# A change to a kernel

A Trainium2 kernel in raw Bass for eight cores. Each change is traced through the code before it is run; then its result is given, and at the end why.

## The inputs

From the reference program:

~~~python
D_MODEL = 1024
BATCH = 16
SEQ = 2048
DEPTH = 1
RW_HEADS = 8
RW_HEAD_DIM = 64
RW_DIM = RW_HEADS * RW_HEAD_DIM
W_LORA = 64
A_LORA = 64
G_LORA = 128
GN_EPS = 64e-5
MLA_HEADS = 8
QK_NOPE = 64
QK_ROPE = 32
V_HEAD = 64
Q_LORA = 384
KV_LORA = 256
ROPE_THETA = 10000.0
Q_BLOCK = 128
N_GROUPS = 4
EXPERTS_PER_GROUP = 8
N_EXPERTS = N_GROUPS * EXPERTS_PER_GROUP
TOP_K = 2
D_EXPERT = 256
EXPERT_BLOCK = 256
NORM_EPS = 1e-6
RW_COLS = 3 * RW_DIM + W_LORA + A_LORA + G_LORA
MLA_COLS = Q_LORA + KV_LORA + QK_ROPE
GATE_COLS = 2 * D_MODEL
IN_COLS = RW_COLS + MLA_COLS + GATE_COLS
def setup_inputs(seed: int = 0) -> dict:
    key = jax.random.key(seed)
    ks = jax.random.split(key, 32)
    f32 = jnp.float32
    def nrm(k, shape, scale):
        return jax.random.normal(k, shape, f32) * scale
    L, D = DEPTH, D_MODEL
    x = jax.random.normal(ks[0], (BATCH, SEQ, D), f32)
    offsets = jax.random.randint(ks[1], (BATCH, 1), 0, 1024, dtype=jnp.int32)
    positions = offsets + jnp.arange(SEQ, dtype=jnp.int32)[None, :]
    return {
        "x": x,
        "positions": positions,
        "mix_norm_g": 1.0 + nrm(ks[2], (L, D), 0.02),
        "w_in": nrm(ks[3], (L, D, IN_COLS), D ** -0.5),
        "rw_mu": jax.random.uniform(ks[4], (L, RW_COLS), f32),
        "rw_w0": jax.random.uniform(ks[5], (L, RW_DIM), f32, -6.0, -1.0),
        "rw_w_up": nrm(ks[6], (L, W_LORA, RW_DIM), 0.1 * W_LORA ** -0.5),
        "rw_a0": nrm(ks[7], (L, RW_DIM), 0.1),
        "rw_a_up": nrm(ks[8], (L, A_LORA, RW_DIM), 0.5 * A_LORA ** -0.5),
        "rw_g_up": nrm(ks[9], (L, G_LORA, RW_DIM), G_LORA ** -0.5),
        "rw_k_k": 0.85 + nrm(ks[10], (L, RW_DIM), 0.02),
        "rw_k_a": 1.0 + nrm(ks[11], (L, RW_DIM), 0.02),
        "rw_r_k": nrm(ks[12], (L, RW_HEADS, RW_HEAD_DIM), 0.1),
        "rw_gn_w": 1.0 + nrm(ks[13], (L, RW_DIM), 0.02),
        "rw_gn_b": nrm(ks[14], (L, RW_DIM), 0.02),
        "mla_g_qa": 1.0 + nrm(ks[15], (L, Q_LORA), 0.02),
        "mla_w_q_up": nrm(ks[16], (L, Q_LORA, MLA_HEADS * (QK_NOPE + QK_ROPE)), Q_LORA ** -0.5),
        "mla_g_kva": 1.0 + nrm(ks[17], (L, KV_LORA), 0.02),
        "mla_w_kv_up": nrm(ks[18], (L, KV_LORA, MLA_HEADS * (QK_NOPE + V_HEAD)), KV_LORA ** -0.5),
        "w_branch_rw": nrm(ks[19], (L, RW_DIM, D), RW_DIM ** -0.5),
        "w_branch_mla": nrm(ks[20], (L, MLA_HEADS * V_HEAD, D), (MLA_HEADS * V_HEAD) ** -0.5),
        "w_out": nrm(ks[21], (L, D, D), D ** -0.5),
        "ffn_norm_g": 1.0 + nrm(ks[22], (L, D), 0.02),
        "moe_w_group": nrm(ks[23], (L, D, N_GROUPS), D ** -0.5),
        "moe_b_group": nrm(ks[24], (L, N_GROUPS), 0.01),
        "moe_w_router": nrm(ks[25], (L, D, N_EXPERTS), D ** -0.5),
        "moe_b_router": nrm(ks[26], (L, N_EXPERTS), 0.01),
        "moe_w_gu": nrm(ks[27], (L, N_EXPERTS, D, 2 * D_EXPERT), D ** -0.5),
        "moe_w_down": nrm(ks[28], (L, N_EXPERTS, D_EXPERT, D), D_EXPERT ** -0.5),
        "final_norm_g": 1.0 + nrm(ks[29], (D,), 0.02),
    }
~~~

## The kernel

This version passes the check below. Parts that the changes do not touch are left out, as marked.

~~~python
import math
import numpy as np
import concourse.bass as bass
import concourse.mybir as mybir
from concourse.bass_utils import run_bass_kernel_spmd
from contextlib import ExitStack
F32 = mybir.dt.float32
BF16 = mybir.dt.bfloat16
I32 = mybir.dt.int32
ALU = mybir.AluOpType
AF = mybir.ActivationFunctionType
AX = mybir.AxisListType
NB = 2
T = 2048
D = 1024
# ... lines 16 to 24 left out
CAP = T * NB
# ... lines 26 to 28 left out
NXG = 6
ATT_SCALE = 1.0 / math.sqrt(96.0)
LOGW_C = -math.exp(-0.5)
def _consts():
# ... lines 33 to 62 left out
    c["ecap"] = np.tile((np.arange(32, dtype=np.float32) * CAP)[None, :], (128, 1))
# ... lines 64 to 147 left out
    def inc(self, name, *steps):
        return self._step(name, 1, steps)
    def dma(self, name, *steps):
        return self._step(name, 16, steps)
    def at(self, *step):
        if step in self.value:
            name, v = self.value[step]
        else:
            name, v = self.known.get(step, ("unknown", 1))
        return self._get(name), v
# ... lines 158 to 161 left out
    def take(self, key):
        self.place[key] = len(self.order)
        self.order.append(key)
        return self.bank(key)
    def bank(self, key):
        return self.banks[self.place[key] % len(self.banks)]
# ... lines 168 to 170 left out
class Mem:
    def __init__(self, nc, tag, lo, hi):
        self.nc, self.tag, self.at, self.hi = nc, tag, lo, hi
    def new(self, name, cols, dt):
        size = cols * (2 if dt == BF16 else 4)
        t = self.nc.alloc_sbuf_tensor_at(f"{self.tag}_{name}", [128, cols], dt, offset=self.at)
        self.at += (size + 31) // 32 * 32
        assert self.at <= self.hi, (self.tag, name, self.at, self.hi)
        return t
class Kernel:
    def __init__(self, known):
# ... lines 182 to 184 left out
        self.T = Ticks(nc, st, known)
# ... lines 186 to 191 left out
        self.h2s = nc.dram_tensor("h2s", [NB * T, D], BF16, kind="Internal").ap()
        self.x1s = nc.dram_tensor("x1s", [NB * T, D], F32, kind="Internal").ap()
# ... lines 194 to 196 left out
        self.bank = [st.enter_context(nc.psum_tensor(f"ps{i}", [128, 512], F32)) for i in range(8)]
        self.win = self.wd["w_in"].rearrange("(c p) n -> p c n", p=128)
        self.place()
    def place(self):
        nc = self.nc
        m = Mem(nc, "c", 16512, 49152)
        self.c = {n: m.new(n, _CONST_SHAPES[n][1], F32) for n in CONST_NAMES if n not in ("mask_ai", "mask_sl")}
        self.pv = {n: m.new(n, W_SHAPES[n][1], F32) for n in PV_NAMES}
# ... lines 205 to 210 left out
        self.tiny = m.new("tiny", 1, F32)
        self.gneps = m.new("gneps", 1, F32)
        self.omm = m.new("omm", 14, F32)
# ... lines 214 to 222 stand in the diff
        self.W12 = m.new("W12", 64, F32)
        self.TID = m.new("TID", 32, I32)
        self.ZI = m.new("ZI", 128, I32)
        self.EQ = m.new("EQ", 2048, BF16)
        self.SD = m.new("SD", 64, I32)
        self.brt = m.new("brt", 36, F32)
        self.ssq = m.new("ssq", 32, F32)
        self.rs = m.new("rs", 32, F32)
        self.eps = m.new("eps", 1, F32)
        lo, hi = m.at, 229344
        m = Mem(nc, "i", lo, hi)
        self.c.update({n: m.new(n, _CONST_SHAPES[n][1], F32) for n in ("mask_ai", "mask_sl")})
        m = Mem(nc, "p", lo, hi)
# ... lines 236 to 251 left out
        self.lw, self.L, self.E3, self.sq, self.ki, self.KK, self.aa, self.bv, self.tk, self.rk = (
            m.new(n, 512, F32) for n in ("lw", "L", "E3", "sq", "ki", "KK", "aa", "bv", "tk", "rk"))
# ... lines 254 to 279 left out
        mla0 = m.at
# ... lines 281 to 296 left out
        m = Mem(nc, "g", mla0, hi)
        self.MT = m.new("MT", 8 * T, BF16)
        self.wg = [[m.new(f"wg{k}_{i}", 1024, BF16) for i in range(2)] for k in range(2)]
        self.wbr = [m.new(f"wbr{i}", 512, BF16) for i in range(2)]
        self.wbm = [m.new(f"wbm{i}", 1024, BF16) for i in range(2)]
# ... lines 302 to 314 stand in the diff
        self.XT = [m.new(f"XT{i}", D, BF16) for i in range(4)]
        self.h = [m.new(f"h{i}", 256, BF16) for i in range(2)]
        self.HT = [m.new(f"HT{i}", 256, BF16) for i in range(2)]
        self.e_t = [m.new(f"t{i}", 256, F32) for i in range(2)]
        self.e_u = [m.new(f"u{i}", 256, F32) for i in range(2)]
        self.Y = [m.new(f"Y{i}", D, BF16) for i in range(4)]
        self.pl = m.new("pl", 1024, F32)
# ... lines 322 to 341 left out
        self.R_all = Ring("all", B)
# ... lines 343 to 390 left out
    def sp(self, e):
        self.sp_setup(e)
        for n, (b, s) in enumerate(self.STAGES):
# ... lines 394 to 396 left out
            e.drain().then_inc(*self.T.inc("end_sp", ("end", "sp", n)))
    def none(self, e, b):
        pass
    def sp_setup(self, e):
        dma = self.T.dma
        for n in CONST_NAMES:
            e.dma_start(out=self.c[n][:], in_=self.cd[n]).then_inc(*dma("consts"))
        for n in PV_NAMES:
            e.dma_start(out=self.pv[n][:], in_=self.wd[n]).then_inc(*dma("consts"))
        e.dma_start(out=self.TID[:], in_=self.tokid).then_inc(*dma("consts"))
        e.dma_start(out=self.brt[:], in_=self.wd["b_rt"].partition_broadcast(128)).then_inc(*dma("consts", ("consts",)))
# ... lines 408 to 414 left out
    def dve_setup(self, v):
        inc, at, c = self.T.inc, self.T.at, self.c
        v.memset(self.ZI[:], 0).then_inc(*inc("setup_dve", ("zi",)))
        v.memset(self.eps[:], 1e-6)
        v.memset(self.tiny[:], 1e-24)
        v.memset(self.gneps[:], 64e-5)
        v.memset(self.MS[:], 0.0)
# ... lines 422 to 427 stand in the diff
        v.tensor_copy(out=self.id2[:], in_=c["half_id"][:])
        v.tensor_scalar_add(out=self.cen[:], in0=c["half_id"][:], scalar1=-1.0 / 64.0)
        v.tensor_scalar(out=self.omm[:], in0=self.pv["pv_mu"][:], scalar1=-1.0, scalar2=1.0, op0=ALU.mult, op1=ALU.add)
        rw = self.pv["pv_rw"]
        v.tensor_scalar_mul(out=self.rwdv[:, 0:8], in0=rw[:, 0:8], scalar1=0.5)
        v.tensor_scalar_mul(out=self.rwdv[:, 8:12], in0=rw[:, 12:16], scalar1=-1.0).then_inc(*inc("setup_dve", ("setup",)))
    def sp_norm(self, e, b):
        for i in range(16):
            g = b * 16 + i
            if i >= 3:
                e.wait_ge(*self.T.at("hb", g - 3))
            e.dma_start(out=self.a_x[i % 3][:], in_=self.x[g * 128:(g + 1) * 128, :]).then_inc(*self.T.dma(f"x_in{i % 3}", ("x", g)))
    def act_norm(self, e, b):
        inc, at = self.T.inc, self.T.at
        if b == 0:
            e.wait_ge(*at("setup"))
        for i in range(16):
# ... lines 445 to 447 left out
            e.activation(out=self.a_sq[:], in_=self.a_x[i % 3][:], func=AF.Square, accum_out=self.ssq[:, i:i + 1]).then_inc(*inc("norm_act", ("ssq", g)))
            e.wait_ge(*at("ssq", g))
            e.activation(out=r, in_=self.ssq[:, i:i + 1], func=AF.Ln, scale=1.0 / D, bias=self.eps[:, 0:1]).then_inc(*inc("norm_act", ("lnx", g)))
            e.wait_ge(*at("lnx", g))
            e.activation(out=r, in_=r, func=AF.Exp, scale=-0.5).then_inc(*inc("norm_act", ("rsx", g)))
    def dve_norm(self, v, b):
        inc, at = self.T.inc, self.T.at
        hTv = self.hT[:].rearrange("p (c t) -> p c t", c=8)
        g1 = self.pv["pv_g1"]
        for i in range(17):
            if i < 16:
# ... lines 459 to 462 left out
                v.tensor_scalar_mul(out=self.a_hb[i % 2][:], in0=self.a_x[i % 3][:], scalar1=self.rs[:, i:i + 1]).then_inc(*inc("norm_dve", ("hb", g)))
            if i > 0:
# ... lines 465 to 468 left out
                v.tensor_tensor(out=hTv[:, :, j * 128:(j + 1) * 128], in0=pt, in1=g1[:].unsqueeze(2).broadcast_to([128, 8, 128]),
                                op=ALU.mult).then_inc(*inc("norm_dve", ("hT", g), ("free", "all", ("xt", g))))
    def pe_norm(self, e, b):
        inc, at = self.T.inc, self.T.at
        for i in range(16):
            g = b * 16 + i
            pt = self.take(e, self.R_all, ("xt", g))
            ptv = pt[:].bitcast(BF16).rearrange("p (c t) -> p c t", c=8)
# ... lines 477 to 480 left out
    def take(self, e, ring, key):
        pt = ring.take(key)
        old = ring.before(key)
        if old is not None:
            e.wait_ge(*self.T.at("free", ring.name, old))
        return pt
    def rounds(self):
        for G in range(-12, 24 * 9 + 8):
# ... lines 489 to 499 left out
        inc, dma, at, c = self.T.inc, self.T.dma, self.T.at, self.c
# ... lines 501 to 585 left out
    def pe_rwkv(self, e, b):
        inc, at, R, RY = self.T.inc, self.T.at, self.R_m, self.R_y
# ... lines 588 to 608 left out
        for front, level, chain, ys, post in self.rounds():
# ... lines 610 to 653 left out
            if chain is not None:
                q, c, sub = chain
# ... lines 656 to 658 left out
                if sub == 0:
# ... lines 660 to 665 left out
                    for h in range(2):
# ... lines 667 to 669 left out
                        hs = slice(h * 64, h * 64 + 64)
# ... lines 671 to 675 left out
                if sub == 1:
# ... lines 677 to 679 left out
                    for h in range(2):
                        hs = slice(h * 64, h * 64 + 64)
# ... lines 682 to 694 left out
            if front is not None:
# ... lines 696 to 699 left out
                sl = slice(tt * 512, (tt + 1) * 512)
# ... lines 701 to 706 left out
                if h == 0 and o in (-12, -11):
# ... lines 708 to 711 left out
                    for x in (o + 12,):
                        hs = slice((hp + x) * 128, (hp + x + 1) * 128)
# ... lines 714 to 789 left out
        inc, at, R, RY = self.T.inc, self.T.at, self.R_m, self.R_y
# ... lines 791 to 900 left out
        inc, at, R, RY = self.T.inc, self.T.at, self.R_m, self.R_y
# ... lines 902 to 1064 left out
        dma, at = self.T.dma, self.T.at
# ... lines 1066 to 1070 left out
    def pe_lat(self, e, b):
        inc, at, R = self.T.inc, self.T.at, self.R_all
        hTv = self.hT[:].rearrange("p (c t) -> p c t", c=8)
        ckv = self.CKVN[:].rearrange("p (k t) -> p k t", k=2)
        for which, n, w in ((0, 3, "w_cq"), (1, 2, "w_ckv")):
            e.wait_ge(*at(w, b))
            wl = self.wlat[which][:, 0:n * 1024].rearrange("p (c n) -> p c n", c=8)
            for tt in range(4):
                sl = slice(tt * 512, (tt + 1) * 512)
# ... lines 1080 to 1107 left out
        inc, at, R = self.T.inc, self.T.at, self.R_all
# ... lines 1109 to 1140 left out
    def dve_lat(self, v, b):
        inc, at, R = self.T.inc, self.T.at, self.R_all
# ... lines 1143 to 1182 left out
        for tt in range(4):
            sl = slice(tt * 512, (tt + 1) * 512)
# ... lines 1185 to 1213 left out
        dma, at = self.T.dma, self.T.at
# ... lines 1215 to 1220 left out
    def pe_attn(self, e, b):
        inc, at = self.T.inc, self.T.at
# ... lines 1223 to 1225 left out
        ones = self.c["allones"]
        for kind, h, qt, *rest in self.attn_order():
            if kind == "qk":
                tt = qt
                sl = slice(tt * 512, (tt + 1) * 512)
# ... lines 1231 to 1260 left out
        inc, at = self.T.inc, self.T.at
# ... lines 1262 to 1283 left out
    def dve_attn(self, v, b):
        inc, at = self.T.inc, self.T.at
        TAB = self.TAB[:].rearrange("p (k t) -> p k t", k=3)
        yv = self.yml[:].rearrange("p (c t) -> p c t", c=8)
        for kind, h, qt, *rest in self.attn_order():
            if kind == "qk":
                tt = qt
                sl = slice(tt * 512, (tt + 1) * 512)
# ... lines 1292 to 1312 left out
        dma, at = self.T.dma, self.T.at
# ... lines 1314 to 1323 left out
    def pe_gate(self, e, b):
        inc, at, R = self.T.inc, self.T.at, self.R_all
# ... lines 1326 to 1328 left out
        for j in range(8):
            p = j % 2
            e.wait_ge(*at("w_gate", b, j))
            for tt in range(4):
                sl = slice(tt * 512, (tt + 1) * 512)
# ... lines 1334 to 1349 left out
    def act_gate(self, e, b):
        inc, at, R = self.T.inc, self.T.at, self.R_all
        MTv = self.MT[:].rearrange("p (c t) -> p c t", c=8)
        def half(n):
            j, tt = n // 4, n % 4
            e.wait_ge(*at("gs", b, n))
            e.activation(out=MTv[:, j, tt * 512:(tt + 1) * 512], in_=self.g_t[0][n % 2][:], func=AF.Copy, scale=0.5).then_inc(*inc("gate_act", ("MT", b, n)))
        for n in range(32):
            j, tt = n // 4, n % 4
            for k in range(2):
# ... lines 1360 to 1362 left out
                e.activation(out=self.g_t[k][n % 2][:], in_=R.bank(("g", k, b, j, tt))[:, :], func=AF.Tanh, scale=0.5).then_inc(*inc("gate_act", ("th", k, b, n), ("free", "all", ("g", k, b, j, tt))))
# ... lines 1364 to 1366 left out
    def dve_gate(self, v, b):
        inc, at, R = self.T.inc, self.T.at, self.R_all
        for n in range(32):
            j, tt = n // 4, n % 4
            for k in range(2):
# ... lines 1372 to 1374 left out
                v.scalar_tensor_tensor(out=t[:], in0=t[:], scalar=1.0, in1=R.bank((("b1", "b2")[k], b, j, tt))[:, :], op0=ALU.add, op1=ALU.mult).then_inc(
                    *inc("gate_dve", ("gmix", k, b, n), ("free", "all", (("b1", "b2")[k], b, j, tt))))
            v.wait_ge(*at("gmix", 1, b, n))
            v.tensor_tensor(out=self.g_t[0][n % 2][:], in0=self.g_t[0][n % 2][:], in1=self.g_t[1][n % 2][:], op=ALU.add).then_inc(*inc("gate_dve", ("gs", b, n)))
    def sp_out(self, e, b):
# ... lines 1380 to 1409 stand in the diff
                    pt = self.take(e, R, ("wo", g, half))
# ... lines 1411 to 1548 stand in the diff
        dma, at = self.T.dma, self.T.at
        for g in range(6):
            e.dma_start(out=self.XA[g][:], in_=self.x1s[g * 128:(g + 1) * 128, :]).then_inc(*dma(f"xa_in{g}", ("xa", g)))
        for s in range(NSLOT):
            i = self.slot(s)
# ... lines 1554 to 1558 left out
    def pool_experts(self, e, b):
        dma, at = self.T.dma, self.T.at
        last_w = e.to_reg(4095)
        e.wait_ge(*at("tok", 63))
        e.wait_ge(*at("TR"))
        e.indirect_dma_start(out=self.TB[:], out_offset=None, in_=self.tokd.rearrange("(r t) o -> r (t o)", t=128),
                             in_offset=bass.IndirectOffsetOnAxis(ap=self.TR[:, 0:1], axis=0)).then_inc(*dma("tok_rows", ("TB",)))
# ... lines 1566 to 1568 left out
        for s in range(NSLOT):
            i = self.slot(s)
            if s >= NXG:
                e.wait_ge(*at("xgt", s - NXG))
            e.indirect_dma_start(out=self.XG[s % NXG][:], out_offset=None, in_=self.h2s[:, :],
                                 in_offset=bass.IndirectOffsetOnAxis(ap=self.XI[:, i:i + 1], axis=0)).then_inc(*dma(f"x_gather{s % NXG}", ("XG", s)))
            if s >= LANES:
                e.wait_ge(*at("py", s - LANES, 1))
            e.indirect_dma_start(out=self.W[s % LANES][:], out_offset=None, in_=self.wbf[:, :], in_offset=bass.IndirectOffsetOnAxis(ap=self.WI[:, i:i + 1], axis=0),
                                 bounds_check=last_w, oob_is_err=False).then_inc(*dma(f"w_gather{s % LANES}", ("W", s)))
    def pe_experts(self, e, b):
# ... lines 1580 to 1587 stand in the diff
        pt = self.take(e, self.R_xt, ("TBt",))
        e.wait_ge(*at("TBf"))
        e.transpose(out=pt[:, 0:128], in_=self.TBf[:], identity=self.c["ident"][:]).then_inc(*inc("exp_pe", ("TBt",)))
        def tokens(s):
            pt = self.take(e, self.R_xt, ("xgt", s))[:].bitcast(BF16).rearrange("p (c t) -> p c t", c=8)
            e.wait_ge(*at("XG", s))
            for c in range(8):
                ins = e.transpose(out=pt[:, c, :], in_=self.XG[s % NXG][:, c * 128:(c + 1) * 128], identity=self.idb[:])
            ins.then_inc(*inc("exp_pe", ("xgt", s)))
        def up(s):
# ... lines 1598 to 1604 left out
            ins.then_inc(*inc("exp_pe", ("gu", s)))
# ... lines 1606 to 1610 left out
        for s in range(NSLOT):
# ... lines 1612 to 1617 left out
            ins.then_inc(*inc("exp_pe", ("hTs", s)))
# ... lines 1619 to 1622 left out
            for half in range(2):
# ... lines 1624 to 1626 left out
                ins.then_inc(*inc("exp_pe", ("py", s, half)))
    def act_experts(self, e, b):
        inc, at = self.T.inc, self.T.at
# ... lines 1630 to 1653 left out
    def dve_plan(self, v):
        inc, at, c = self.T.inc, self.T.at, self.c
        own, nb, en, ct, po, pc = c["own"], self.nb, self.en, self.ct, self.po, self.pc
        v.wait_ge(*at("cnt"))
        v.tensor_copy(out=ct[:], in_=self.R_ht.bank(("cnt",))[:, 0:32]).then_inc(*inc("plan_dve", ("ct",), ("free", "ht", ("cnt",))))
# ... lines 1659 to 1662 left out
        v.reduce_sum(out=nb[:], in_=self.pl[:].rearrange("p (x j) -> p x j", x=32), axis=AX.X).then_inc(*inc("plan_dve", ("nb",)))
        v.wait_ge(*at("nb"))
        v.tensor_tensor_scan(out=en[:], data0=c["allones"][:, 0:32], data1=nb[:], initial=0.0, op0=ALU.mult, op1=ALU.add).then_inc(*inc("plan_dve", ("en",)))
# ... lines 1666 to 1671 left out
        v.reduce_sum(out=pc[:, 0:3], in_=po[:, 0:96].rearrange("p (k x) -> p k x", k=3), axis=AX.X).then_inc(*inc("plan_dve", ("red",)))
# ... lines 1673 to 1685 left out
        v.tensor_scalar(out=self.dg[:], in0=c["ident"][:, 0:96], scalar1=pc[:, 9:10], scalar2=None, op0=ALU.mult).then_inc(*inc("plan_dve", ("dg",)))
# ... lines 1687 to 1694 left out
        v.scalar_tensor_tensor(out=po[:, 192:224], in0=po[:, 160:192], scalar=128.0, in1=c["ecap"][:], op0=ALU.mult, op1=ALU.subtract).then_inc(*inc("plan_dve", ("bs",)))
        v.wait_ge(*at("bs"))
        spv = self.sp_[:].rearrange("p (n x) -> p n x", n=64)
        v.tensor_tensor(out=spv, in0=self.EQ[:].rearrange("p (n x) -> p n x", n=64), in1=po[:, 192:224].unsqueeze(1).broadcast_to([128, 64, 32]), op=ALU.mult).then_inc(*inc("plan_dve", ("spd",)))
        v.wait_ge(*at("spd"))
        v.reduce_sum(out=self.sb[:], in_=spv, axis=AX.X).then_inc(*inc("plan_dve", ("sbd",)))
# ... lines 1701 to 1703 left out
        inc, at = self.T.inc, self.T.at
# ... lines 1705 to 1725 left out
            v.tensor_copy(out=self.Y[s % 4][:, 512:1024], in_=self.R_py.bank(("py", s, 1))[:, :]).then_inc(*inc("exp_dve", ("Y1", s), ("free", "py", ("py", s, 1))))
    def sp_final(self, e, b):
        dma, at = self.T.dma, self.T.at
# ... lines 1729 to 1736 left out
    def pool_final(self, e, b):
        for n in range(64):
            if n >= 8:
                e.wait_ge(*self.T.at("add", n - 8))
            e.indirect_dma_start(out=self.YK[n % 8][:], out_offset=None, in_=self.ysd[:, :],
                                 in_offset=bass.IndirectOffsetOnAxis(ap=self.SD[:, n:n + 1], axis=0)).then_inc(*self.T.dma(f"y_gather{n % 8}", ("yk", n)))
    def act_final(self, e, b):
        inc, at = self.T.inc, self.T.at
# ... lines 1745 to 1753 left out
        inc, at = self.T.inc, self.T.at
# ... lines 1755 to 1799 left out
~~~

## The check

Each version is built for the chip and then run in the instruction-level simulator with its race detector on. The run must end, and the outputs must be finite and agree with the reference within bounds. A version can fail by a data race, a semaphore race, a deadlock, NaN or inf, wrong values, a read of memory that it has not written, or a refusal by the build. The simulator fills memory that was never written with NaN and refuses most reads of bytes that still belong to an earlier tile.

## Change 1, to the kernel above

~~~diff
--- before.py
+++ after.py
@@ -214,9 +214,8 @@
         self.rwdv = m.new("rwdv", 12, F32)
         self.waup = m.new("waup", 512, BF16)
         self.gup = m.new("gup", 512, BF16)
-        self.LG = m.new("LG", 36, F32)
-        self.R8 = m.new("R8", 192, F32)
-        self.MM = m.new("MM", 32, F32)
+        self.sub = m.new("sub", 128, BF16)
+        self.onb = m.new("onb", 128, BF16)
         self.MS = m.new("MS", 32, F32)
         self.SRf = m.new("SRf", 64, F32)
         self.SR = m.new("SR", 64, I32)
@@ -302,13 +301,22 @@
         self.g_t = [[m.new(f"t{k}_{i}", 512, F32) for i in range(2)] for k in range(2)]
         self.wo = m.new("wo", 8 * D, BF16)
         self.wrt = m.new("wrt", 288, F32)
-        self.g_x = [m.new(f"x{i}", D, F32) for i in range(2)]
-        self.g_acc = [m.new(f"acc{i}", D, F32) for i in range(2)]
-        self.g_h2 = m.new("h2", D, F32)
-        self.g_h2T = m.new("h2T", D, F32)
+        self.g_sq = m.new("sq", D, BF16)
+        m = Mem(nc, "o", lo, mla0)
+        self.g_x = [m.new(f"x{i}", D, F32) for i in range(3)]
+        self.g_acc = [m.new(f"acc{i}", D, F32) for i in range(4)]
+        self.g_xT = [m.new(f"xT{i}", 4096, F32) for i in range(2)]
         self.g_gf = m.new("gff", D, F32)
-        self.g_hb = [m.new(f"hb{i}", D, BF16) for i in range(2)]
-        self.g_sq = m.new("sq", D, BF16)
+        self.g_hb = [m.new(f"hb{i}", D, BF16) for i in range(3)]
+        self.g_lT = m.new("lT", 512, F32)
+        self.g_LG = m.new("LG", 144, F32)
+        self.g_r = m.new("r", 104, F32)
+        self.g_m4 = m.new("m4", 16, F32)
+        self.g_m32 = m.new("m32", 128, F32)
+        self.g_mt = m.new("mt", 128, F32)
+        self.g_f, self.g_eq, self.g_sc, self.g_cs, self.g_sl = (m.new(n, 128, F32) for n in ("f", "eq", "sc", "cs", "sl"))
+        self.g_MM, self.g_ex = (m.new(n, 128, BF16) for n in ("MM", "ex"))
+        self.g_sp = m.new("sp", 256, F32)
         m = Mem(nc, "e", lo, hi)
         self.W = [m.new(f"W{i}", 6144, BF16) for i in range(LANES)]
         self.XG = [m.new(f"XG{i}", D, BF16) for i in range(NXG)]
@@ -422,6 +430,8 @@
         v.wait_ge(*at("consts"))
         v.tensor_copy(out=self.idb[:], in_=c["ident"][:])
         v.tensor_copy(out=self.mask2[:, 0:128], in_=c["mask_su"][:])
+        v.tensor_copy(out=self.sub[:], in_=c["mask_su"][:])
+        v.tensor_copy(out=self.onb[:], in_=c["allones"][:])
         v.tensor_copy(out=self.mask2[:, 128:256], in_=c["mask_iu"][:])
         v.tensor_copy(out=self.mask_ai[:], in_=c["mask_ai"][:])
         v.tensor_copy(out=self.mask_sl[:], in_=c["mask_sl"][:])
@@ -1380,30 +1390,32 @@
         dma, at = self.T.dma, self.T.at
         e.dma_start(out=self.wrt[:].rearrange("p (c n) -> p c n", c=8), in_=self.wd["w_rt"].rearrange("(c p) n -> p c n", p=128)).then_inc(*dma("w_rt", ("w_rt", b)))
         e.dma_start(out=self.g_gf[:], in_=self.wd["g_ffn"].partition_broadcast(128)).then_inc(*dma("g_ffn", ("g_ffn", b)))
-        for i in range(18):
+        for i in range(19):
             if i < 16:
                 g = b * 16 + i
-                if i >= 2:
-                    e.wait_ge(*at("acc", g - 2))
-                e.dma_start(out=self.g_x[i % 2][:], in_=self.x[g * 128:(g + 1) * 128, :]).then_inc(*dma(f"x_again{i % 2}", ("xx", g)))
-            if 1 <= i < 17:
-                g = b * 16 + i - 1
+                if i >= 3:
+                    e.wait_ge(*at("acc", g - 3))
+                e.dma_start(out=self.g_x[i % 3][:], in_=self.x[g * 128:(g + 1) * 128, :]).then_inc(*dma(f"x_again{i % 3}", ("xx", g)))
+            if 2 <= i < 18:
+                g = b * 16 + i - 2
                 e.wait_ge(*at("acc", g))
-                e.dma_start(out=self.x1s[g * 128:(g + 1) * 128, :], in_=self.g_acc[(i - 1) % 2][:]).then_inc(*dma(f"x1_out{(i - 1) % 2}", ("x1", g)))
+                e.dma_start(out=self.x1s[g * 128:(g + 1) * 128, :], in_=self.g_acc[(i - 2) % 4][:]).then_inc(*dma(f"x1_out{(i - 2) % 4}", ("x1", g)))
+            if i >= 3:
+                g = b * 16 + i - 3
                 e.wait_ge(*at("h2b", g))
-                e.dma_start(out=self.h2s[g * 128:(g + 1) * 128, :], in_=self.g_hb[(i - 1) % 2][:]).then_inc(*dma(f"h2_out{(i - 1) % 2}", ("h2s", g)))
-        for i in (14, 15):
-            g = b * 16 + i
-            e.wait_ge(*at("x1", g))
-            e.wait_ge(*at("h2s", g))
+                e.dma_start(out=self.h2s[g * 128:(g + 1) * 128, :], in_=self.g_hb[(i - 3) % 3][:]).then_inc(*dma(f"h2_out{(i - 3) % 3}", ("h2s", g)))
+        for i in range(12, 16):
+            e.wait_ge(*at("x1", b * 16 + i))
+        for i in range(13, 16):
+            e.wait_ge(*at("h2s", b * 16 + i))
     def pe_out(self, e, b):
         inc, at, R = self.T.inc, self.T.at, self.R_all
         MTv = self.MT[:].rearrange("p (c t) -> p c t", c=8)
         wov = self.wo[:].rearrange("p (c n) -> p c n", c=8)
-        h2T = self.g_h2T[:].rearrange("p (c t) -> p c t", c=8)
         wrt = self.wrt[:].rearrange("p (c n) -> p c n", c=8)
+        ident = self.c["ident"]
         e.wait_ge(*at("w_out", b))
-        for i in range(17):
+        for i in range(21):
             if i < 16:
                 g = b * 16 + i
                 for half in range(2):
@@ -1411,138 +1423,217 @@
                     for c in range(8):
                         ins = e.matmul(out=pt[:, :], lhsT=MTv[:, c, i * 128:(i + 1) * 128], rhs=wov[:, c, half * 512:(half + 1) * 512], start=c == 0, stop=c == 7)
                     ins.then_inc(*inc("out_pe", ("wo", g, half)))
-            if i > 0:
+            if 1 <= i < 17:
                 g = b * 16 + i - 1
-                e.wait_ge(*at("h2", g))
+                e.wait_ge(*at("acc", g))
                 for k in range(2):
-                    pt = self.take(e, R, ("h2T", g, k))
+                    pt = self.take(e, R, ("x1T", g, k))
                     for q in range(4):
                         c = k * 4 + q
-                        ins = e.transpose(out=pt[:, q * 128:(q + 1) * 128], in_=self.g_h2[:, c * 128:(c + 1) * 128], identity=self.c["ident"][:])
-                    ins.then_inc(*inc("out_pe", ("h2T", g, k)))
-                if i == 1:
-                    e.wait_ge(*at("w_rt", b))
-                e.wait_ge(*at("h2Ts", g))
-                pl = self.take(e, R, ("lg", g))
-                for c in range(8):
-                    ins = e.matmul(out=pl[:, 0:36], lhsT=h2T[:, c, :], rhs=wrt[:, c, :], start=c == 0, stop=c == 7)
-                ins.then_inc(*inc("out_pe", ("lg", g)))
-                pR = self.take(e, R, ("rank", g))
-                e.wait_ge(*at("MM", g))
-                e.matmul(out=pR[:, 0:32], lhsT=self.c["allones"][:], rhs=self.MS[:], start=True, stop=False)
-                e.matmul(out=pR[:, 0:32], lhsT=self.c["mask_su"][:], rhs=self.MM[:], start=False, stop=True).then_inc(*inc("out_pe", ("rank", g)))
+                        ins = e.transpose(out=pt[:, q * 128:(q + 1) * 128], in_=self.g_acc[(i - 1) % 4][:, c * 128:(c + 1) * 128], identity=ident[:])
+                    ins.then_inc(*inc("out_pe", ("x1T", g, k)))
+            if i >= 5 and (i - 5) % 4 == 0 and i < 21:
+                q = (i - 5) // 4
+                if q < 4:
+                    G = b * 4 + q
+                    xT = self.g_xT[q % 2][:].rearrange("p (c t) -> p c t", c=8)
+                    pt = self.take(e, R, ("lgT", G))
+                    if q == 0:
+                        e.wait_ge(*at("wrtg", b))
+                    e.wait_ge(*at("x1Tc", b * 16 + 4 * q + 3, 1))
+                    for c in range(8):
+                        ins = e.matmul(out=pt[0:36, :], lhsT=wrt[:, c, :], rhs=xT[:, c, :], start=c == 0, stop=c == 7)
+                    ins.then_inc(*inc("out_pe", ("lgT", G)))
+            if i >= 6 and (i - 6) % 4 == 0:
+                G = b * 4 + (i - 6) // 4
+                pt = self.take(e, R, ("lg", G))
+                e.wait_ge(*at("lgTc", G))
+                for t in range(4):
+                    ins = e.transpose(out=pt[:, t * 36:(t + 1) * 36], in_=self.g_lT[0:36, t * 128:(t + 1) * 128], identity=ident[0:36, 0:36])
+                ins.then_inc(*inc("out_pe", ("lg", G)))
+            if i >= 8 and (i - 8) % 4 == 0:
+                G = b * 4 + (i - 8) // 4
+                pt = self.take(e, R, ("rank", G))
+                e.wait_ge(*at("ex", G))
+                ptv = pt[:, 0:128].rearrange("p (t x) -> p t x", t=4)
+                e.matmul(out=ptv, lhsT=self.onb[:], rhs=self.g_ex[:].rearrange("p (x t) -> p t x", t=4), start=True, stop=False)
+                e.matmul(out=ptv, lhsT=self.sub[:], rhs=self.g_MM[:].rearrange("p (x t) -> p t x", t=4), start=False, stop=True).then_inc(*inc("out_pe", ("rank", G)))
     def act_out(self, e, b):
-        inc, at = self.T.inc, self.T.at
-        r8 = self.R8
-        for i in range(17):
+        inc, at, R = self.T.inc, self.T.at, self.R_all
+        for i in range(21):
             if i < 16:
                 g = b * 16 + i
                 r = self.rs[:, i:i + 1]
                 e.wait_ge(*at("acc", g))
-                e.activation(out=self.g_sq[:], in_=self.g_acc[i % 2][:], func=AF.Square, accum_out=self.ssq[:, i:i + 1]).then_inc(*inc("out_act", ("ss2", g)))
+                e.activation(out=self.g_sq[:], in_=self.g_acc[i % 4][:], func=AF.Square, accum_out=self.ssq[:, i:i + 1]).then_inc(*inc("out_act", ("ss2", g)))
                 e.wait_ge(*at("ss2", g))
                 e.activation(out=r, in_=self.ssq[:, i:i + 1], func=AF.Ln, scale=1.0 / D, bias=self.eps[:, 0:1]).then_inc(*inc("out_act", ("ln2", g)))
                 e.wait_ge(*at("ln2", g))
                 e.activation(out=r, in_=r, func=AF.Exp, scale=-0.5).then_inc(*inc("out_act", ("rs2", g)))
-            if i > 0:
+            if i >= 8 and (i - 8) % 4 == 0:
+                G = b * 4 + (i - 8) // 4
+                e.wait_ge(*at("gsh", G))
+                e.activation(out=self.g_r[:, 48:64], in_=self.g_r[:, 32:48], func=AF.Exp).then_inc(*inc("out_act", ("gex", G)))
+                e.wait_ge(*at("dif", G))
+                e.activation(out=self.g_r[:, 76:80], in_=self.g_r[:, 72:76], func=AF.Exp).then_inc(*inc("out_act", ("dex", G)))
+            if 1 <= i < 17:
                 g = b * 16 + i - 1
-                e.wait_ge(*at("ngm", g))
-                e.activation(out=r8[:, 12:16], in_=self.LG[:, 0:4], func=AF.Exp, bias=r8[:, 1:2], accum_out=r8[:, 2:3]).then_inc(*inc("out_act", ("gsum", g)))
-                e.wait_ge(*at("dif", g))
-                e.activation(out=r8[:, 4:5], in_=r8[:, 4:5], func=AF.Exp).then_inc(*inc("out_act", ("dex", g)))
+                q, t = (i - 1) // 4, (i - 1) % 4
+                xT = self.g_xT[q % 2][:].rearrange("p (c t) -> p c t", c=8)
+                for k in range(2):
+                    e.wait_ge(*at("x1T", g, k))
+                    if q >= 2 and t == 0 and k == 0:
+                        e.wait_ge(*at("lgT", b * 4 + q - 2))
+                    e.activation(out=xT[:, k * 4:(k + 1) * 4, t * 128:(t + 1) * 128], in_=R.bank(("x1T", g, k))[:, :].rearrange("p (c t) -> p c t", c=4), func=AF.Copy).then_inc(
+                        *inc("out_act", ("x1Tc", g, k), ("free", "all", ("x1T", g, k))))
+            if i >= 5 and (i - 5) % 4 == 0:
+                G = b * 4 + (i - 5) // 4
+                e.wait_ge(*at("lgT", G))
+                if i > 5:
+                    e.wait_ge(*at("lg", G - 1))
+                e.activation(out=self.g_lT[0:36, :], in_=R.bank(("lgT", G))[0:36, :], func=AF.Copy).then_inc(*inc("out_act", ("lgTc", G), ("free", "all", ("lgT", G))))
+    def dve_group(self, v, G):
+        inc, at, R = self.T.inc, self.T.at, self.R_all
+        r = self.g_r
+        LG = self.g_LG[:].rearrange("p (t n) -> p t n", t=4)
+        q = G % 4
+        if q:
+            v.wait_ge(*at("gex", G - 1))
+        v.wait_ge(*at("lg", G))
+        v.wait_ge(*at("rs2", (G // 4) * 16 + 4 * q + 3))
+        v.tensor_tensor(out=LG, in0=R.bank(("lg", G))[:, 0:144].rearrange("p (t n) -> p t n", t=4), in1=self.rs[:, 4 * q:4 * q + 4].unsqueeze(2).broadcast_to([128, 4, 36]), op=ALU.mult).then_inc(
+            *inc("out_dve", ("lg0", G), ("free", "all", ("lg", G))))
+        v.wait_ge(*at("lg0", G))
+        v.tensor_tensor(out=LG, in0=LG, in1=self.brt[:].unsqueeze(1).broadcast_to([128, 4, 36]), op=ALU.add).then_inc(*inc("out_dve", ("LG", G)))
+        v.wait_ge(*at("LG", G))
+        v.reduce_max(out=r[:, 0:4], in_=LG[:, :, 0:4], axis=AX.X).then_inc(*inc("out_dve", ("gmx", G)))
+        v.wait_ge(*at("gmx", G))
+        gmx = r[:, 0:4].unsqueeze(2).broadcast_to([128, 4, 4])
+        v.tensor_tensor(out=r[:, 16:32].rearrange("p (t k) -> p t k", t=4), in0=LG[:, :, 0:4], in1=gmx, op=ALU.is_equal).then_inc(*inc("out_dve", ("geq", G)))
+        v.tensor_tensor(out=r[:, 32:48].rearrange("p (t k) -> p t k", t=4), in0=LG[:, :, 0:4], in1=gmx, op=ALU.subtract).then_inc(*inc("out_dve", ("gsh", G)))
+        v.wait_ge(*at("geq", G))
+        v.tensor_tensor_scan(out=r[:, 80:96], data0=self.g_m4[:], data1=r[:, 16:32], initial=0.0, op0=ALU.mult, op1=ALU.add).then_inc(*inc("out_dve", ("gsc", G)))
+        v.wait_ge(*at("gsc", G))
+        v.scalar_tensor_tensor(out=r[:, 16:32], in0=r[:, 80:96], scalar=1.0, in1=r[:, 16:32], op0=ALU.is_equal, op1=ALU.mult).then_inc(*inc("out_dve", ("g1", G)))
+        v.wait_ge(*at("g1", G))
+        v.tensor_scalar(out=self.g_f[:].rearrange("p (g k) -> p g k", k=8), in0=r[:, 16:32].unsqueeze(2).broadcast_to([128, 16, 8]),
+                        scalar1=-1.0, scalar2=1e30, op0=ALU.add, op1=ALU.mult).then_inc(*inc("out_dve", ("pen", G)))
+        v.wait_ge(*at("pen", G))
+        fin = self.g_f[:].rearrange("p (t x) -> p t x", t=4)
+        v.tensor_tensor(out=fin, in0=fin, in1=LG[:, :, 4:36], op=ALU.add).then_inc(*inc("out_dve", ("fin", G)))
+    def dve_choice(self, v, G):
+        inc, at = self.T.inc, self.T.at
+        r = self.g_r
+        fin = self.g_f[:].rearrange("p (t x) -> p t x", t=4)
+        EQ = self.EQ[:].rearrange("p (g k x) -> p g k x", g=32, k=2)[:, 4 * G:4 * G + 4]
+        eq, sc = self.g_eq, self.g_sc
+        eqv, scv = eq[:].rearrange("p (t x) -> p t x", t=4), sc[:].rearrange("p (t x) -> p t x", t=4)
+        for k in range(2):
+            v.wait_ge(*(at("fin2", G) if k else at("fin", G)))
+            v.reduce_max(out=r[:, 64 + 4 * k:68 + 4 * k], in_=fin, axis=AX.X).then_inc(*inc("out_dve", ("top", G, k)))
+            v.wait_ge(*at("top", G, k))
+            v.tensor_tensor(out=eqv, in0=fin, in1=r[:, 64 + 4 * k:68 + 4 * k].unsqueeze(2).broadcast_to([128, 4, 32]), op=ALU.is_equal).then_inc(*inc("out_dve", ("eq", G, k)))
+            v.wait_ge(*at("eq", G, k))
+            v.tensor_tensor_scan(out=sc[:], data0=self.g_m32[:], data1=eq[:], initial=0.0, op0=ALU.mult, op1=ALU.add).then_inc(*inc("out_dve", ("sc", G, k)))
+            v.wait_ge(*at("sc", G, k))
+            v.scalar_tensor_tensor(out=EQ[:, :, k, :], in0=scv, scalar=1.0, in1=eqv, op0=ALU.is_equal, op1=ALU.mult).then_inc(*inc("out_dve", ("first", G, k)))
+            v.wait_ge(*at("first", G, k))
+            if k == 0:
+                v.scalar_tensor_tensor(out=fin, in0=EQ[:, :, 0, :], scalar=-2e30, in1=fin, op0=ALU.mult, op1=ALU.add).then_inc(*inc("out_dve", ("fin2", G)))
+        if G % 4:
+            v.wait_ge(*at("dex", G - 1))
+        v.tensor_tensor(out=r[:, 72:76], in0=r[:, 68:72], in1=r[:, 64:68], op=ALU.subtract).then_inc(*inc("out_dve", ("dif", G)))
+        MM = self.g_MM[:].rearrange("p (x t) -> p t x", t=4)
+        if G:
+            v.wait_ge(*at("rank", G - 1))
+        v.tensor_tensor(out=MM, in0=EQ[:, :, 0, :], in1=EQ[:, :, 1, :], op=ALU.add).then_inc(*inc("out_dve", ("MM", G)))
+        v.wait_ge(*at("MM", G))
+        MMx = self.g_MM[:].rearrange("p (x t) -> p x t", t=4)
+        csx = self.g_cs[:].rearrange("p (x t) -> p x t", t=4)
+        v.tensor_tensor_scan(out=self.g_cs[:], data0=self.g_mt[:], data1=self.g_MM[:], initial=0.0, op0=ALU.mult, op1=ALU.add).then_inc(*inc("out_dve", ("cs", G)))
+        v.wait_ge(*at("cs", G))
+        if G:
+            v.wait_ge(*at("MS", G - 1))
+        v.tensor_tensor(out=csx, in0=csx, in1=self.MS[:].unsqueeze(2).broadcast_to([128, 32, 4]), op=ALU.add).then_inc(*inc("out_dve", ("cm", G)))
+        v.wait_ge(*at("cm", G))
+        v.tensor_tensor(out=self.g_ex[:].rearrange("p (x t) -> p x t", t=4), in0=csx, in1=MMx, op=ALU.subtract).then_inc(*inc("out_dve", ("ex", G)))
+        v.tensor_copy(out=self.MS[:], in_=csx[:, :, 3]).then_inc(*inc("out_dve", ("MS", G)))
+    def dve_place(self, v, G):
+        inc, at, R = self.T.inc, self.T.at, self.R_all
+        r = self.g_r
+        EQ = self.EQ[:].rearrange("p (g k x) -> p g k x", g=32, k=2)[:, 4 * G:4 * G + 4]
+        W12 = self.W12[:, 8 * G:8 * G + 8].rearrange("p (t k) -> p t k", k=2)
+        v.wait_ge(*at("rank", G))
+        v.tensor_tensor(out=self.g_sl[:].rearrange("p (t x) -> p t x", t=4), in0=R.bank(("rank", G))[:, 0:128].rearrange("p (t x) -> p t x", t=4),
+                        in1=self.c["ecap"][:].unsqueeze(1).broadcast_to([128, 4, 32]), op=ALU.add).then_inc(*inc("out_dve", ("slot", G), ("free", "all", ("rank", G))))
+        v.wait_ge(*at("slot", G))
+        spv = self.g_sp[:].rearrange("p (k t x) -> p k t x", k=2, t=4)
+        for k in range(2):
+            v.tensor_tensor(out=spv[:, k], in0=EQ[:, :, k, :], in1=self.g_sl[:].rearrange("p (t x) -> p t x", t=4), op=ALU.mult).then_inc(*inc("out_dve", ("sp", G, k)))
+        v.wait_ge(*at("sp", G, 1))
+        v.reduce_sum(out=r[:, 96:104], in_=self.g_sp[:].rearrange("p (n x) -> p n x", x=32), axis=AX.X).then_inc(*inc("out_dve", ("sr", G)))
+        v.wait_ge(*at("sr", G))
+        srt = r[:, 96:104].rearrange("p (k t) -> p t k", k=2)
+        v.tensor_copy(out=self.SRf[:, 8 * G:8 * G + 8].rearrange("p (t k) -> p t k", k=2), in_=srt)
+        v.tensor_copy(out=self.SR[:, 8 * G:8 * G + 8].rearrange("p (t k) -> p t k", k=2), in_=srt).then_inc(*inc("out_dve", ("SR", G)))
+        v.wait_ge(*at("gex", G))
+        v.reduce_sum(out=r[:, 4:8], in_=r[:, 48:64].rearrange("p (t k) -> p t k", t=4), axis=AX.X).then_inc(*inc("out_dve", ("gs", G)))
+        v.wait_ge(*at("dex", G))
+        v.tensor_scalar_add(out=r[:, 8:12], in0=r[:, 76:80], scalar1=1.0).then_inc(*inc("out_dve", ("de1", G)))
+        v.wait_ge(*at("de1", G))
+        v.reciprocal(out=r[:, 4:12], in_=r[:, 4:12]).then_inc(*inc("out_dve", ("rec", G)))
+        v.wait_ge(*at("rec", G))
+        v.tensor_tensor(out=W12[:, :, 0], in0=r[:, 8:12], in1=r[:, 4:8], op=ALU.mult).then_inc(*inc("out_dve", ("w1", G)))
+        v.wait_ge(*at("w1", G))
+        v.tensor_tensor(out=W12[:, :, 1], in0=r[:, 4:8], in1=W12[:, :, 0], op=ALU.subtract).then_inc(*inc("out_dve", ("w2", G)))
     def dve_out(self, v, b):
         inc, at, R = self.T.inc, self.T.at, self.R_all
-        r8, LG = self.R8, self.LG
-        EQ = self.EQ[:].rearrange("p (n x) -> p n x", n=64)
-        g2 = self.pv["pv_g2"]
-        h2T = self.g_h2T[:].rearrange("p (c t) -> p c t", c=8)
         if b == 0:
             v.wait_ge(*at("setup"))
-        for i in range(17):
+        for m, n in ((self.g_m4, 4), (self.g_m32, 32), (self.g_mt, 4)):
+            v.memset(m[:], 1.0).then_inc(*inc("out_dve", ("ones", b, m.name)))
+            v.wait_ge(*at("ones", b, m.name))
+            v.memset(m[:].rearrange("p (a n) -> p a n", n=n)[:, :, 0:1], 0.0).then_inc(*inc("out_dve", ("gmask", b, m.name)))
+        v.wait_ge(*at("gmask", b, self.g_mt.name))
+        v.wait_ge(*at("w_rt", b))
+        wrt = self.wrt[:].rearrange("p (c n) -> p c n", c=8)
+        v.tensor_tensor(out=wrt, in0=wrt, in1=self.pv["pv_g2"][:].unsqueeze(2).broadcast_to([128, 8, 36]), op=ALU.mult).then_inc(*inc("out_dve", ("wrtg", b)))
+        for i in range(22):
             if i < 16:
                 g = b * 16 + i
-                acc = self.g_acc[i % 2]
+                acc = self.g_acc[i % 4]
                 v.wait_ge(*at("xx", g))
-                if i >= 2:
-                    v.wait_ge(*at("x1", g - 2))
+                if i >= 4:
+                    v.wait_ge(*at("x1", g - 4))
+                    v.wait_ge(*at("x1T", g - 4, 1))
                 for half in range(2):
                     hs = slice(half * 512, (half + 1) * 512)
                     v.wait_ge(*at("wo", g, half))
                     steps = [("acc", g)] if half else []
-                    v.tensor_tensor(out=acc[:, hs], in0=R.bank(("wo", g, half))[:, :], in1=self.g_x[i % 2][:, hs], op=ALU.add).then_inc(*inc("out_dve", ("free", "all", ("wo", g, half)), *steps))
+                    v.tensor_tensor(out=acc[:, hs], in0=R.bank(("wo", g, half))[:, :], in1=self.g_x[i % 3][:, hs], op=ALU.add).then_inc(*inc("out_dve", ("free", "all", ("wo", g, half)), *steps))
+            if 1 <= i < 17:
+                g = b * 16 + i - 1
                 v.wait_ge(*at("rs2", g))
-                if i > 0:
-                    v.wait_ge(*at("h2T", g - 1, 1))
-                v.tensor_scalar_mul(out=self.g_h2[:], in0=acc[:], scalar1=self.rs[:, i:i + 1]).then_inc(*inc("out_dve", ("h2", g)))
-                v.wait_ge(*at("h2", g))
-                if i == 0:
+                if i == 1:
                     v.wait_ge(*at("g_ffn", b))
-                if i >= 2:
-                    v.wait_ge(*at("h2s", g - 2))
-                v.tensor_tensor(out=self.g_hb[i % 2][:], in0=self.g_h2[:], in1=self.g_gf[:], op=ALU.mult).then_inc(*inc("out_dve", ("h2b", g)))
-            if i > 0:
-                g = b * 16 + i - 1
-                for k in range(2):
-                    v.wait_ge(*at("h2T", g, k))
-                    steps = [("h2Ts", g)] if k else []
-                    v.tensor_tensor(out=h2T[:, k * 4:(k + 1) * 4, :], in0=R.bank(("h2T", g, k))[:, :].rearrange("p (c t) -> p c t", c=4),
-                                    in1=g2[:, k * 4:(k + 1) * 4].unsqueeze(2).broadcast_to([128, 4, 128]), op=ALU.mult).then_inc(*inc("out_dve", ("free", "all", ("h2T", g, k)), *steps))
-                v.wait_ge(*at("lg", g))
-                v.tensor_tensor(out=LG[:], in0=R.bank(("lg", g))[:, 0:36], in1=self.brt[:], op=ALU.add).then_inc(*inc("out_dve", ("LG", g), ("free", "all", ("lg", g))))
-                v.wait_ge(*at("LG", g))
-                v.reduce_max(out=r8[:, 0:1], in_=LG[:, 0:4], axis=AX.X).then_inc(*inc("out_dve", ("gmx", g)))
-                v.wait_ge(*at("gmx", g))
-                v.tensor_scalar(out=r8[:, 8:12], in0=LG[:, 0:4], scalar1=r8[:, 0:1], scalar2=None, op0=ALU.is_equal).then_inc(*inc("out_dve", ("geq", g)))
-                v.tensor_scalar_mul(out=r8[:, 1:2], in0=r8[:, 0:1], scalar1=-1.0).then_inc(*inc("out_dve", ("ngm", g)))
-                v.wait_ge(*at("geq", g))
-                v.tensor_scalar(out=r8[:, 16:48].rearrange("p (g k) -> p g k", g=4), in0=r8[:, 8:12].unsqueeze(2).broadcast_to([128, 4, 8]),
-                                scalar1=-1.0, scalar2=1e30, op0=ALU.add, op1=ALU.mult).then_inc(*inc("out_dve", ("pen", g)))
-                v.wait_ge(*at("pen", g))
-                v.tensor_tensor(out=r8[:, 16:48], in0=r8[:, 16:48], in1=LG[:, 4:36], op=ALU.add).then_inc(*inc("out_dve", ("fin", g)))
-                v.wait_ge(*at("fin", g))
-                v.max(out=r8[:, 48:56], in_=r8[:, 16:48]).then_inc(*inc("out_dve", ("top", g)))
-                v.wait_ge(*at("top", g))
-                v.tensor_tensor(out=r8[:, 4:5], in0=r8[:, 49:50], in1=r8[:, 48:49], op=ALU.subtract).then_inc(*inc("out_dve", ("dif", g)))
-                for k in range(2):
-                    v.tensor_scalar(out=EQ[:, 2 * g + k, :], in0=r8[:, 16:48], scalar1=r8[:, 48 + k:49 + k], scalar2=None, op0=ALU.is_equal).then_inc(*inc("out_dve", ("eq", g, k)))
-                v.wait_ge(*at("eq", g, 1))
-                if i > 1:
-                    v.wait_ge(*at("rank", g - 1))
-                    v.tensor_tensor(out=self.MS[:], in0=self.MS[:], in1=self.MM[:], op=ALU.add).then_inc(*inc("out_dve", ("MS", g)))
-                elif b:
-                    v.tensor_tensor(out=self.MS[:], in0=self.MS[:], in1=self.MM[:], op=ALU.add).then_inc(*inc("out_dve", ("MS", g)))
-                if g:
-                    v.wait_ge(*at("MS", g))
-                v.tensor_tensor(out=self.MM[:], in0=EQ[:, 2 * g, :], in1=EQ[:, 2 * g + 1, :], op=ALU.add).then_inc(*inc("out_dve", ("MM", g)))
-                v.wait_ge(*at("gsum", g))
-                v.reciprocal(out=r8[:, 3:4], in_=r8[:, 2:3]).then_inc(*inc("out_dve", ("gr2", g)))
-                v.wait_ge(*at("dex", g))
-                v.tensor_scalar_add(out=r8[:, 4:5], in0=r8[:, 4:5], scalar1=1.0).then_inc(*inc("out_dve", ("de1", g)))
-                v.wait_ge(*at("de1", g))
-                v.reciprocal(out=r8[:, 4:5], in_=r8[:, 4:5]).then_inc(*inc("out_dve", ("de2", g)))
-                v.wait_ge(*at("de2", g))
-                v.tensor_tensor(out=self.W12[:, 2 * g:2 * g + 1], in0=r8[:, 4:5], in1=r8[:, 3:4], op=ALU.mult).then_inc(*inc("out_dve", ("w1", g)))
-                v.wait_ge(*at("w1", g))
-                v.tensor_tensor(out=self.W12[:, 2 * g + 1:2 * g + 2], in0=r8[:, 3:4], in1=self.W12[:, 2 * g:2 * g + 1], op=ALU.subtract).then_inc(*inc("out_dve", ("w2", g)))
-                v.wait_ge(*at("rank", g))
-                v.tensor_tensor(out=r8[:, 120:152], in0=R.bank(("rank", g))[:, 0:32], in1=self.c["ecap"][:], op=ALU.add).then_inc(*inc("out_dve", ("slot", g), ("free", "all", ("rank", g))))
-                v.wait_ge(*at("slot", g))
-                for k in range(2):
-                    v.tensor_tensor(out=r8[:, 152:184], in0=EQ[:, 2 * g + k, :], in1=r8[:, 120:152], op=ALU.mult).then_inc(*inc("out_dve", ("sp", g, k)))
-                    v.wait_ge(*at("sp", g, k))
-                    v.reduce_sum(out=self.SRf[:, 2 * g + k:2 * g + k + 1], in_=r8[:, 152:184], axis=AX.X).then_inc(*inc("out_dve", ("sr", g, k)))
-                    v.wait_ge(*at("sr", g, k))
-                v.tensor_copy(out=self.SR[:, 2 * g:2 * g + 2], in_=self.SRf[:, 2 * g:2 * g + 2]).then_inc(*inc("out_dve", ("SR", g)))
+                if i >= 4:
+                    v.wait_ge(*at("h2s", g - 3))
+                v.scalar_tensor_tensor(out=self.g_hb[(i - 1) % 3][:], in0=self.g_acc[(i - 1) % 4][:], scalar=self.rs[:, i - 1:i], in1=self.g_gf[:], op0=ALU.mult, op1=ALU.mult).then_inc(*inc("out_dve", ("h2b", g)))
+            if i >= 6 and (i - 6) % 4 == 0:
+                self.dve_group(v, b * 4 + (i - 6) // 4)
+            if i >= 7 and (i - 7) % 4 == 0:
+                self.dve_choice(v, b * 4 + (i - 7) // 4)
+            if i >= 8 and (i - 8) % 4 == 0:
+                self.dve_place(v, b * 4 + (i - 8) // 4)
     def pool_out(self, e, b):
         if b == 0:
             e.wait_ge(*self.T.at("tok0"))
-        for i in range(16):
-            g = b * 16 + i
-            e.wait_ge(*self.T.at("SR", g))
-            for k in range(2):
-                n = 2 * g + k
+        for q in range(4):
+            G = b * 4 + q
+            e.wait_ge(*self.T.at("SR", G))
+            for n in range(8 * G, 8 * G + 8):
                 e.indirect_dma_start(out=self.tokd[:, :], out_offset=bass.IndirectOffsetOnAxis(ap=self.SR[:, n:n + 1], axis=0),
-                                     in_=self.TID[:, g:g + 1], in_offset=None).then_inc(*self.T.dma("tok_scatter", ("tok", n)))
+                                     in_=self.TID[:, n // 2:n // 2 + 1], in_offset=None).then_inc(*self.T.dma("tok_scatter", ("tok", n)))
     def slot(self, s):
         return (s % LANES) * RUN + s // LANES
     def sp_experts(self, e, b):
@@ -1580,8 +1671,7 @@
         inc, at = self.T.inc, self.T.at
         ones = self.c["allones"]
         pt = self.take(e, self.R_ht, ("cnt",))
-        e.matmul(out=pt[:, 0:32], lhsT=ones[:], rhs=self.MS[:], start=True, stop=False)
-        e.matmul(out=pt[:, 0:32], lhsT=ones[:], rhs=self.MM[:], start=False, stop=True).then_inc(*inc("exp_pe", ("cnt",)))
+        e.matmul(out=pt[:, 0:32], lhsT=ones[:], rhs=self.MS[:], start=True, stop=True).then_inc(*inc("exp_pe", ("cnt",)))
         pt = self.take(e, self.R_py, ("bc",))
         e.wait_ge(*at("dg"))
         e.matmul(out=pt[:, 0:96], lhsT=ones[:], rhs=self.dg[:], start=True, stop=True).then_inc(*inc("exp_pe", ("bc",)))
~~~

### Trace

1. The diff in order:
   - Region c: `LG`, `R8`, `MM` go; `sub` and `onb` (128 BF16) come.
   - A new region "o" from `lo` to `mla0`: 3 `g_x`, 4 `g_acc`, 2 `g_xT`, 3 `g_hb` and the routing scratch. `g_sq` stays in "g".
   - `dve_setup`: fills `sub` and `onb`.
   - `sp_out`: per-slot semaphores `x_again` 0-2, `x1_out` 0-3, `h2_out` 0-2.
   - `pe_out`: transposes x1, logits transposed per four tiles, rank per four tiles.
   - `act_out`: copies x1T, lgT; two Exp per group.
   - `dve_group`, `dve_choice`, `dve_place`, `dve_out`: the routing.
   - `pool_out`: waits per group.
   - `pe_experts`: count from `MS` alone.

2. Space. Region c loses 160+768+128 = 1056 bytes and gains 512. "o" in bytes: 12288 + 16384 + 32768 + 4096 + 6144 + 2048 + 576 + 416 + 64 + 512 + 512 + 2560 + 512 + 1024 = 79904. The value of `mla0` rests on lines left out. MT starts at `mla0` while the gate still needs earlier activations, so hT (32768) and yml (eight chunks) plausibly lie below it. No refusal can be shown.

3. Does "o" overwrite something live? It overlays region p, which the gate stage reads. Ordering rests on the stage joins around `("end", "sp", n)`, partly left out. The out stage itself reads only MT and `wo`, both in "g".

4. SP buffers. `g_x[i % 3]` is reloaded after `at("acc", g - 3)`, DVE's last read of it. `g_acc[(i - 2) % 4]` is stored at trip i for tile i-2; tile i-4's store is awaited by DVE with `at("x1", g - 4)`. `g_hb`: h2b of local tile i-1 waits `at("h2s", g - 3)` from i=4, and tile 3 reuses slot 0 there. Each slot has its own semaphore, whose next DMA follows a wait on the last one, so no two DMAs share a count. At the end x1 12-15 and h2s 13-15 are awaited: every slot once.

5. Other readers of `g_acc`. PE transposes it: DVE waits `at("x1T", g - 4, 1)`. ACT Square reads it: DVE took `rs2` of that tile one trip after writing it. DVE's own h2b read is three trips earlier, and a later `rs2` wait covers it: ACT made that `rs2` after waiting for an `acc` that DVE wrote after this read.

6. `g_xT`. ACT fills `xT[q % 2]` for tiles 4q to 4q+3; PE's lgT waits `x1Tc` of tile 4q+3, half 1, ACT's last copy. At q=2, t=0 ACT waits `lgT` of q=0. `g_lT` is rewritten after `at("lg", G - 1)`. Both close.

7. Can the ring of eight banks lock? PE at trip 8: wo8 (2), x1T7 (2), rank0; trip 9: wo9, x1T8, lgT1; trip 10: wo10, x1T9, lg1. wo10a reuses the bank of x1T7a, freed by ACT at trip 8 after gex(0) and dex(0); those need gsh(0) and dif(0) from DVE trips 6 and 7. x1T9a reuses rank0's bank, freed by `slot` in DVE trip 8. x1T7b needs lg0, freed in DVE trip 6, which needs lg0 from PE trip 6 and rs2(5). rank0 needs `ex(0)` from DVE trip 7, which needs only wo7 and earlier. Everything points backwards.

8. The tail. lgT at 5, 9, 13, 17; lg at 6, 10, 14, 18; rank at 8, 12, 16, 20. PE and ACT run to 20, DVE to 21, covering group, choice 19 and place 20. ACT at 20 waits gsh and dif, made in 18 and 19; DVE's place then gets gex, dex.

9. Router arithmetic. `wrt` is scaled in place by g2 per chunk after `w_rt`; PE waits `wrtg`. Logits times `rs` plus `brt` equal the old ones. `lgT` is [36, 512], exactly one bank. Four transposes fill columns 0-143; the Trainium skill's PSUM page says transposes packed in one bank are fine, as nothing accumulates.

10. First-match scans. `g_m4` (t k), `g_m32` (t x) and `g_mt` (x t) have zero at each run's start, so the state restarts. `sc == 1` times eq marks the first equal element only. Penalty -1e30 and removal -2e30 stay finite and ordered, so the second max stays inside the group.

11. Ranks. `cs` counts inclusively over t, adds `MS`, minus `MM` gives the exclusive count; `MS` takes t=3. For G=1, MS holds group 0's counts, awaited by `at("MS", G - 1)`. Per-partition counts reach at most 32, since the two choices differ, exact in BF16; PSUM sums are fp32. PE reads `g_MM` and `g_ex`; DVE waits `rank(G - 1)` before both writes. After the last group MS is the whole total, so dropping MM in `cnt` agrees.

12. Chains inside DVE: lg0, LG, gmx, geq, gsc, g1, pen, fin; then top, eq, sc, first. Each read follows a wait on its writer, as the Trainium skill requires since the drain does not make a same-engine read-after-write safe. Reciprocal of `r[:, 4:12]` waits `de1`, a later tick than `gs` on the same counter, so both halves are there. ACT reads 32-47 and 72-75; DVE rewrites them after `gex(G-1)`, `dex(G-1)`, and for q=0 place already took those waits.

13. Placement. `g_sp` is (k t x), the sums (k t), copied to (t k) in SR columns 8G to 8G+7; `n // 2` gives tile 4G+t. W12 has the same order. GpSimd waits `SR(G)`.

14. Legality. DVE takes at most one PSUM input, in `acc`, `lg0`, `slot`; GpSimd touches none. Operands have at most two free dims. `sub`, `onb` are written before `setup`, which DVE awaits before `ex`, so PE gets them through `ex`. Masks use `m.name`, an attribute the handles carry.

15. Weighing. No fault follows from the printed lines. The riskiest new access is the reuse of `g_acc` among DVE, ACT, PE and the store, closed by `v.wait_ge(*at("x1T", g - 4, 1))` with the x1 and rs2 waits. Remaining doubt is the unseen size and liveness below `mla0`. The forecast is a pass.

Verdict before the run: it passes the check (chance of passing: 82 in 100).

### Result

The version passed the check. It also gave the right result on a Trainium2 chip.

## Why change 1 passed

A near version deadlocked:

~~~text
DeadlockException: Deadlock detected!
simulate(): machine quiescent with 5 timeline(s) still parked — deadlock:
  Core 0: DVE is stuck at I-40047 (EventSemaphore, just before kernel.py:1580): unknown (Sem177) is 0 and must be >= 1. Nothing found on this core adds to it.
  Core 0: PL is stuck at I-45840 (EventSemaphore): end_dve (Sem104) is 5 and must be >= 6. DVE I-40057 (Drain, just after kernel.py:1588) would add 1, but comes 10 instructions after I-40047, where DVE is stuck; 8 more instructions would add to it.
[cut]
~~~

From that version to this one:

~~~diff
--- before.py
+++ after.py
@@ -1461,5 +1461,5 @@
     def act_out(self, e, b):
         inc, at, R = self.T.inc, self.T.at, self.R_all
-        for i in range(20):
+        for i in range(21):
             if i < 16:
                 g = b * 16 + i
~~~

The place that the near version breaks is the tail of the out stage, where each engine's trip count must reach the last group. The ACT Exps run under `if i >= 8 and (i - 8) % 4 == 0`, at trips 8, 12, 16 and 20. Only trip 20 serves group b*4+3, so `for i in range(21)` in `act_out` is needed, although the x1T copies end at trip 16 and the lgT copies at 17. On DVE, `dve_place` runs at trip 20 of `range(22)` and waits `at("gex", G)`, then `at("dex", G)`.

With `range(20)` nothing increments for `gex` of group 3. By the code, `at` falls back to `("unknown", 1)` for a step that nothing recorded. The message fits: DVE waits for `unknown (Sem177)` to reach 1, and nothing on the core adds to it. The message does not name the step, but the count does: after the gex wait come nine more instructions through the `w2` subtract, so the Drain is tenth, as the message says ("10 instructions after"). Pool, with `end_dve` at 5 and 6 needed, is held behind it. The rule, from the code: every awaited step must be issued by some trip of its producer's loop. In the passing version trip 20 waits `gsh` and `dif`, made in DVE trips 18 and 19, so no cycle arises.

The trace in hindsight. The forecast was right. Step 8 decided it: it set ACT's trip 20 against DVE's place at 20 and the `gsh` and `dif` of trips 18 and 19. Step 3 says too much in "reads only `MT` and `wo`": the stage also reads `wrt`, which lies in "g" too, the scratch in "o" that it fills itself, and constants in region c; its point, that nothing made earlier is read from "o", stands. The sums recount to 79904, 1056 and 512 bytes, and step 7's bank reuse (wo10a on x1T7a, x1T9a on rank0, x1T7b on lg0) holds in a ring of eight. Steps 2 and 3 rested on left-out lines for `mla0` and the stage joins, and step 14 assumed the handles carry `m.name`; the result settles that the build accepted both and that the check found no overlap.

To carry over. When a loop is pipelined with work every fourth trip, compute the last trip of each conditional block on each engine and check that the loop bound reaches it, for every step that another engine awaits.
